# A change to a kernel

A Trainium2 kernel in raw Bass. Each change is traced through the code before it is run; then its result is given, and at the end why.

## The inputs

From the reference program:

~~~python
D_MODEL = 1024
BATCH = 1
SEQ = 1024
DEPTH = 1
DEC_BATCH = 1
DEC_SEQ = 64
PAST_LEN = 128
CHUNK = 64
SB_HEADS = 8
SB_HEAD_DIM = 128
SB_WIDTH = SB_HEADS * SB_HEAD_DIM
Q_BLOCK = 128
HG_HEADS = 8
HG_KEY_DIM = 128
HG_VAL_DIM = 128
HG_KEY_WIDTH = HG_HEADS * HG_KEY_DIM
HG_VAL_WIDTH = HG_HEADS * HG_VAL_DIM
HG_BLOCK = CHUNK // 4
LB_FLOOR = 1e-30
N_EXPERTS = 64
TOP_K = 8
N_GROUPS = 8
TOPK_GROUPS = 4
D_EXPERT = 256
D_SHARED = 256
ROUTE_SCALE = 2.5
EXPERT_BLOCK = 128
NEG_BIG = -1e9
ALPHA = (2 * DEPTH) ** 0.25
BETA = (8 * DEPTH) ** -0.25
LN_EPS = 1e-5
RMS_EPS = 1e-6
IN_SPLITS = (SB_WIDTH, SB_WIDTH, SB_WIDTH, HG_KEY_WIDTH, HG_KEY_WIDTH, HG_VAL_WIDTH, HG_VAL_WIDTH, D_MODEL, D_MODEL)
IN_WIDTH = sum(IN_SPLITS)
kernel_name = "stickbreak_hgrn2_moe_deepnorm_stream"
F32 = jnp.float32
_drawn_inputs = setup_inputs
def setup_inputs(seed: int = 0) -> dict:
    key = jax.random.key(seed)
    ks = jax.random.split(key, 24)
    def nrm(k, shape, scale):
        return jax.random.normal(k, shape, F32) * scale
    col_scale = jnp.asarray(np.concatenate(
        [np.full((s,), BETA if i in (2, 5) else 1.0, np.float32) for i, s in enumerate(IN_SPLITS)]))
    return {
        "x_prompt": nrm(ks[0], (BATCH, SEQ, D_MODEL), 1.0),
        "x_sample": nrm(ks[1], (DEC_BATCH, DEC_SEQ, D_MODEL), 1.0),
        "cache_sb_k": nrm(ks[2], (DEPTH, DEC_BATCH, PAST_LEN, SB_HEADS, SB_HEAD_DIM), 1.0),
        "cache_sb_v": nrm(ks[3], (DEPTH, DEC_BATCH, PAST_LEN, SB_HEADS, SB_HEAD_DIM), BETA),
        "state_hgrn": nrm(ks[4], (DEPTH, DEC_BATCH, HG_HEADS, HG_KEY_DIM, HG_VAL_DIM), 0.5),
        "ln_in_g": 1.0 + nrm(ks[5], (D_MODEL,), 0.02),
        "ln_in_b": nrm(ks[6], (D_MODEL,), 0.02),
        "w_in": nrm(ks[7], (DEPTH, D_MODEL, IN_WIDTH), D_MODEL ** -0.5) * col_scale,
        "w_out": nrm(ks[8], (DEPTH, SB_WIDTH, D_MODEL), SB_WIDTH ** -0.5 * BETA),
        "hg_norm": 1.0 + nrm(ks[9], (DEPTH, HG_VAL_DIM), 0.02),
        "hg_lb_logits": nrm(ks[10], (DEPTH, HG_KEY_WIDTH), 0.1),
        "ln1_g": 1.0 + nrm(ks[11], (DEPTH, D_MODEL), 0.02),
        "ln1_b": nrm(ks[12], (DEPTH, D_MODEL), 0.02),
        "w_router": nrm(ks[13], (DEPTH, D_MODEL, N_EXPERTS), D_MODEL ** -0.5),
        "router_bias": nrm(ks[14], (DEPTH, N_EXPERTS), 0.01),
        "w_exp_gate": nrm(ks[15], (DEPTH, N_EXPERTS, D_MODEL, D_EXPERT), D_MODEL ** -0.5),
        "w_exp_up": nrm(ks[16], (DEPTH, N_EXPERTS, D_MODEL, D_EXPERT), D_MODEL ** -0.5),
        "w_exp_down": nrm(ks[17], (DEPTH, N_EXPERTS, D_EXPERT, D_MODEL), D_EXPERT ** -0.5 * BETA),
        "w_sh_gate": nrm(ks[18], (DEPTH, D_MODEL, D_SHARED), D_MODEL ** -0.5),
        "w_sh_up": nrm(ks[19], (DEPTH, D_MODEL, D_SHARED), D_MODEL ** -0.5),
        "w_sh_down": nrm(ks[20], (DEPTH, D_SHARED, D_MODEL), D_SHARED ** -0.5 * BETA),
        "ln2_g": 1.0 + nrm(ks[21], (DEPTH, D_MODEL), 0.02),
        "ln2_b": nrm(ks[22], (DEPTH, D_MODEL), 0.02),
    }
def setup_inputs(seed=0):
    import zlib
    import numpy as np
    out = dict(_drawn_inputs(seed))
    spreads = {}
    factors = {'cache_sb_k': 3.578, 'state_hgrn': 8.0, 'hg_norm': 3.02, 'ln2_g': 2.749, 'ln2_b': 2.828}
    for name, (base, spread) in spreads.items():
        noise = np.random.default_rng([zlib.crc32(name.encode()), seed]).standard_normal(out[name].shape)
        drawn = base * np.exp(spread * noise) if base else spread * noise
        out[name] = __import__('jax').numpy.asarray(drawn.astype(out[name].dtype))
    for name, factor in factors.items():
        out[name] = (out[name] * factor).astype(out[name].dtype)
    return out
~~~

## The kernel

This version passes the check below. Parts that the changes do not touch are left out, as marked.

~~~python
from contextlib import ExitStack
import concourse.bass as bass
import numpy as np
from concourse import mybir
F32 = mybir.dt.float32
I32 = mybir.dt.int32
U32 = mybir.dt.uint32
F32R = mybir.dt.float32r
ACT = mybir.ActivationFunctionType
ALU = mybir.AluOpType
AX = mybir.AxisListType
P = 128
D = 1024
KT = D // P
# ... lines 15 to 17 left out
HEADS = 8
# ... lines 19 to 26 left out
SCALE = P ** -0.5
# ... lines 28 to 74 left out
def split_high(act, hi, x):
    return act.activation(hi, x, ACT.Copy)
# ... lines 77 to 91 left out
def build(nc, a, o):
    ctx = ExitStack()
    with ctx:
        def sb(name, shape, dt=F32):
            return ctx.enter_context(nc.sbuf_tensor(name, shape, dt))
# ... lines 97 to 105 left out
        before = sb("before", [P, P])
# ... lines 107 to 117 left out
        with ExitStack() as mix_ctx:
            def msb(name, shape, dt=F32):
                return mix_ctx.enter_context(nc.sbuf_tensor(name, shape, dt))
            xT = [msb(name, [P, KT, T], F32R) for name in ("xTh", "xTl")]
            woh, wol = (x[:, :, 0:D] for x in xT)
            with ExitStack() as c2:
# ... lines 124 to 127 left out
                small = c2.enter_context(nc.sbuf_tensor("small", [P, 2], F32))
# ... lines 129 to 139 left out
def constants(nc, ident, ones, before):
    with Phase(nc, "set_up") as (block, (set_up,)):
        @block.gpsimd
        def _(pool):
# ... lines 144 to 147 left out
            pool.affine_select(out=before[:, :], in_=before[:, :], compare_op=ALU.is_ge, fill=0.0, base=-1,
                               pattern=[[1, P]], channel_multiplier=-1).then_inc(set_up, 1)
            pool.affine_select(out=ident[:, :], in_=ident[:, :], compare_op=ALU.not_equal, fill=1.0, base=0,
                               pattern=[[-1, P]], channel_multiplier=1).then_inc(set_up, 1)
            pool.wait_ge(set_up, 5)
class Weights:
    def __init__(self, nc, name):
        self.nc, self.name = nc, name
    def __enter__(self):
        self.stack = ExitStack()
        self.raw = self.stack.enter_context(self.nc.sbuf_tensor(self.name + "_raw", [P, 2, KT, P], F32))
        self.high, self.low = (self.stack.enter_context(self.nc.sbuf_tensor(self.name + n, [P, 2, KT, P], F32R))
# ... lines 160 to 177 left out
class MixerSteps:
    def __init__(self):
        self.list, self.groups, self.last, self.at = [], [], [], {}
# ... lines 181 to 183 left out
        for h in range(HEADS):
            f, i, r = (self.three(x, h) for x in ("hf", "hi", "I"))
            n = self.three("N", h - 1) if h else [None] * 3
# ... lines 187 to 202 left out
        self.tail = self.add(self.three("N", HEADS - 1))
        self.count, done = [], [0, 0]
        for n, (kind, _, _) in enumerate(self.list):
            e = 0 if kind == "N" else n % 2
            done[e] += 1
            self.count.append((e, done[e]))
# ... lines 209 to 212 left out
    def add(self, entries):
        lo = len(self.list)
        for kind, h, i in entries:
            if kind in COLUMNS and i == 0:
                self.groups.append((kind, h))
                self.last.append(None)
            if kind in COLUMNS:
                self.last[self.groups.index((kind, h))] = len(self.list) + 1
            self.at[kind, h, i] = len(self.list)
            self.list.append((kind, h, i))
        return lo, len(self.list)
    def wait_evacuated(self, eng, sems, kind, h, n=3):
        need = {}
        for i in range(n):
            e, c = self.count[self.at[kind, h, i]]
# ... lines 228 to 230 left out
def mixer(nc, a, o, xn_d, st, xT, woh, wol, ps, ident, ones, before, trir, cap, masks, lbc, small, mT_d):
    S = MixerSteps()
    UN = attention_units()
    NU = len(UN)
    LEAD = 3
    NG = len(S.groups)
    base = 4
    Z, C, PB, OH, KE, SU = (0, 1), 2, (0, 1), 2, 3, 4
    XD = np.cumsum([0] + DIFFS).tolist()
    XE = np.cumsum([0] + EXPS).tolist()
    diag = [n for n, u in enumerate(UN) if u[5]]
    with ExitStack() as c:
        def sb(name, shape, dt=F32):
            return c.enter_context(nc.sbuf_tensor(name, shape, dt))
        w = c.enter_context(Weights(nc, "w_mix"))
        qT, kT, rT, bT, kh, tmp, lsa, hg, gh, gs, oT, osbT = (
            sb(n + "_m", [P, T]) for n in "qT kT rT bT kh tmp lsa hg gh gs oT osbT".split())
        hq = sb("hq_m", [P, 2, T])
        rs = hg
        vrow, krow, vi = (sb(n + "_m", [P, NT, P]) for n in "vrow krow vi".split())
        st_ = sb("states_m", [P, 4, P])
        aT, ke = sb("aT_m", [P, 2, P]), sb("ke_m", [P, 2, P])
        ckr, ckT, cv = (sb(n + "_m", [P, P]) for n in "ckr ckT cv".split())
        eb = sb("eb_m", [P, NT])
        with ExitStack() as attention_only:
            z, l = (attention_only.enter_context(nc.sbuf_tensor(n + "_m", [P, b, 512], F32)) for n, b in (("z", 5), ("l", 3)))
            sph, spl = (attention_only.enter_context(nc.sbuf_tensor(n + "_m", [P, 3, 512], F32R)) for n in ("sph", "spl"))
        with ExitStack() as entry_only:
            xr = entry_only.enter_context(nc.sbuf_tensor("xr_m", [P, 4, D], F32))
            g_in, b_in = (entry_only.enter_context(nc.sbuf_tensor(n + "_m", [P, D], F32)) for n in ("g_in", "b_in"))
            tri = entry_only.enter_context(nc.sbuf_tensor("tri", [P, 2, P], F32))
        x, pm = sb("x_m", [P, 2, NL + 1, 256]), sb("pm_m", [P, 2, NL + 1, P])
        qe = sb("qe_m", [P, T])
        epsc, hn = small[:, 0:1], small[:, 1:2]
        with Phase(nc, "arrived0 arrived1 rounded split mm_done act_read dve_read hn_in ck_in cv_in s_in v_out k_out s_out m_out "
# ... lines 266 to 278 stand in the diff
            CONSTANTS = 3 + 3 * NL + 2
            def turned_tile(part, t, b):
                m = rows(t)
                return (part[:, 4 * b:4 * b + 4, t * P:t * P + m],
                        ps[:, 2 * (t % 2) + b, :].rearrange("p (k n) -> p k n", k=4)[:, :, 0:m])
            PA, PD = 7, 5 + NT
            staged = [w.raw[:, 0, :, :].rearrange("p k n -> p (k n)"), w.raw[:, 1, :, :].rearrange("p k n -> p (k n)"),
                      qT[:, 0:D], kT[:, 0:D], rT[:, 0:D], hq[:, HEADS % 2, 0:D],
                      vrow[:, 0:KT, :].rearrange("p t c -> p (t c)"), krow[:, 0:KT, :].rearrange("p t c -> p (t c)")]
            projected = S.last[-1]
            EARLY = 4
            def destination(kind, h, i):
                if kind in ("V", "I", "K"):
                    rowbuf = {"V": vrow, "I": vi, "K": krow}[kind]
                    return rowbuf[:DEC, NT - 1, :] if i == 2 else rowbuf[:, 4 * i:4 * i + 4, :]
                if kind == "X":
                    return ckT[:, :]
                c0, cw = CHUNKS[i]
                if kind == "hq":
                    return hq[:, h % 2, c0:c0 + cw]
                return {"q": qT, "k": kT, "v": rT, "hf": bT, "hi": rT, "hg": hg, "gh": gh, "gs": gs, "N": rs}[kind][:, c0:c0 + cw]
            def source(n):
                kind, h, i = S.list[n]
                bank = 5 + n % 3
                if kind in ("V", "I", "K"):
                    return ps[:DEC, bank, 0:P] if i == 2 else ps[:, bank, :].rearrange("p (t c) -> p t c", t=4)
                if kind == "X":
                    return ps[:, bank, 0:P]
                return ps[:, bank, 0:CHUNKS[i][1]]
            def room_for(eng, kind, h, seen):
                if (kind, h) in seen or h == 0:
                    return
                seen.add((kind, h))
                if kind == "V":
                    eng.wait_ge(v_out, 32 * h)
                if kind == "K":
                    eng.wait_ge(k_out, 32 * h)
                if kind in ("hg", "gh"):
                    eng.wait_ge(merged, h)
                if kind == "gs":
                    eng.wait_ge(m_out, 16 * h)
            @block.sync
            def _(sp):
                def load(g):
# ... lines 323 to 326 left out
                    sp.dma_start(w.raw[:, g % 2, :, :], a["w_in"][0].rearrange("(k p) n -> p k n", p=P)[:, :, c0:c0 + P]) \
                        .then_inc(arrived[g % 2], 16)
# ... lines 329 to 340 left out
                def cache_keys_in(h):
                    if h:
                        sp.wait_ge(mm_done, S.at["X", h - 1, 0] + 1)
                    sp.dma_start(ckr[:, :], a["cache_sb_k"][0, 0, :, h, :]).then_inc(ck_in, 16)
                def cache_values_in(h):
                    if h:
                        sp.wait_ge(o_done, NU * h)
                    sp.dma_start(cv[:, :], a["cache_sb_v"][0, 0, :, h, :]).then_inc(cv_in, 16)
                def merged_out(h):
                    sp.wait_ge(merged, h + 1 if h < HEADS - 1 else HEADS - 1 + len(CHUNKS))
                    sp.dma_start(mT_d[:, h, :], gs[:, :]).then_inc(m_out, 16)
# ... lines 352 to 354 left out
                        sp.wait_ge(x_out[t % 4], 16 * (t // 4))
                        sp.wait_ge(turned, t - 3)
                    src = a["x_prompt"][0, t * P:t * P + m, :] if t < NT - 1 else a["x_sample"][0, :, :]
                    sp.dma_start(xr[:m, t % 4, :], src).then_inc(x_in[t % 4], 16)
                def x_store(t):
                    m = rows(t)
                    sp.wait_ge(xn_ready, t + 1)
                    sp.dma_start(xn_d[t * P:t * P + m, :], xr[:m, t % 4, :]).then_inc(x_out[t % 4], 16)
                x_load(0)
                x_load(1)
                sp.dma_start(g_in[:, :], a["ln_in_g"].partition_broadcast(P)).then_inc(par_in, 16)
                sp.dma_start(b_in[:, :], a["ln_in_b"].partition_broadcast(P)).then_inc(par_in, 16)
                x_load(2)
                load(0)
                x_load(3)
                load(1)
                with nc.allow_non_contiguous_dma(reason="a few numbers, once"):
                    sp.dma_start(hn, a["hg_norm"].rearrange("a c -> c a")).then_inc(hn_in, 16)
                    sp.dma_start(lbc[:, 0, :], a["hg_lb_logits"].rearrange("a (h c) -> c (a h)", c=P)).then_inc(lb_in, 16)
                cache_keys_in(0)
                cache_values_in(0)
                state_in(0)
                for t in range(NT):
                    x_store(t)
                    if t + 4 < NT:
                        x_load(t + 4)
                for g in range(2, NG):
                    load(g)
                    h, i = (g - base) // 9, (g - base) % 9
                    if g >= base and i == 3:
                        S.wait_evacuated(sp, read, "V", h)
                        rows_out(vrow, o[3], o[6], h, v_out)
                        S.wait_evacuated(sp, read, "K", h)
                        rows_out(krow, o[2], o[5], h, k_out)
                        if h:
                            states_out(h - 1)
# ... lines 391 to 401 stand in the diff
                sp.wait_ge(y_done, NT * (HEADS - 1))
                sp.wait_ge(v_out, 32 * HEADS)
                sp.wait_ge(k_out, 32 * HEADS)
                for k in range(HEADS):
                    sp.dma_start(staged[k], a["w_out"][0, k * P:(k + 1) * P, :]).then_inc(wo_in, 16)
                states_out(HEADS - 1)
                merged_out(HEADS - 1)
                sp.wait_ge(v_out, 32 * HEADS)
                sp.wait_ge(k_out, 32 * HEADS)
                sp.wait_ge(s_out, 32 * HEADS)
                sp.wait_ge(m_out, 16 * HEADS)
            @block.tensor
            def _(pe):
                def fill(span):
                    for n in range(*span):
                        kind, h, i = S.list[n]
                        if n >= 3:
                            e, cnt = S.count[n - 3]
                            pe.wait_ge(read[e], cnt)
                        bank = 5 + n % 3
                        if kind in COLUMNS:
                            g = S.groups.index((kind, h))
                            if i == 0:
                                pe.wait_ge(split, g + 1)
                            c0, cw = CHUNKS[i]
                            if n < S.pre[0] + 6:
                                pe.wait_ge(x_low, 2 * -(-(c0 + cw) // P))
                            for k in range(KT):
                                mm = split_product(pe, ps[:, bank, 0:cw], w.high[:, g % 2, k, :], w.low[:, g % 2, k, :],
                                                   xT[0][:, k, c0:c0 + cw], xT[1][:, k, c0:c0 + cw], k == 0, k == KT - 1)
                        elif kind == "N":
                            if i == 0 or h == HEADS - 1:
                                pe.wait_ge(squares, h + 1 + (i if h == HEADS - 1 else 0))
                            c0, cw = CHUNKS[i]
                            mm = pe.matmul(ps[:, bank, 0:cw], ones[:, :], rs[:, c0:c0 + cw], start=True, stop=True)
# ... lines 437 to 446 left out
                        mm.then_inc(mm_done, 1)
                def attention(h):
                    u0 = NU * h
                    def scores(n):
                        bank, j, qa, wd, c0, dg, first, last = UN[n]
# ... lines 452 to 468 left out
                    def sums(n):
# ... lines 470 to 472 left out
                        if n == 0 and h == 0:
                            pe.wait_ge(built, CONSTANTS)
# ... lines 475 to 554 left out
                            else:
                                pe.wait_ge(s_done, j)
                            mm = pe.matmul(ps[:, OH, off:off + m], st_[:, 2 if cn == NT - 1 else cn % 2, :], qe[:, c0:c0 + m],
                                           start=False, stop=True)
                        mm.then_inc(y_done, 1)
                        pe.wait_ge(ke_copied, j + 1)
                        if j:
                            pe.wait_ge(s_done, j)
                        pe.matmul(ps[:, SU, 0:P], ke[:m, j % 2, :], vi[:m, cn, :], start=True, stop=True).then_inc(su_done, 1)
                    fill(S.hgrn[h][0])
                    products(0)
                    for cn in range(NT):
                        if cn + 1 < NT:
                            products(cn + 1)
                        fill(S.hgrn[h][cn + 1])
                        outputs(cn)
                def turn(t):
                    m = rows(t)
                    pe.wait_ge(xn_ready, t + 1)
                    if t >= 2:
                        pe.wait_ge(x_low, 2 * (t - 1))
                    for k in range(KT):
                        mm = pe.transpose(ps[:, 2 * (t % 2) + k // 4, (k % 4) * P:(k % 4) * P + m], xr[:m, t % 4, k * P:(k + 1) * P],
                                          ident[:m, :m])
                    mm.then_inc(turned, 1)
                for t in range(NT):
                    turn(t)
                    if t in (3, 4, 6, 7):
                        n = (3, 4, 6, 7).index(t)
                        fill((n, n + 1))
                fill((4, S.pre[1]))
                for h in range(HEADS):
                    attention(h)
                    hgrn(h)
                fill(S.tail)
# ... lines 590 to 611 stand in the diff
                    act.wait_ge(oT_copied, 3 * (h + 1))
                    act.wait_ge(g_done, 2 * (h + 1))
                    act.activation(rs[:, :], oT[:, :], ACT.Square).then_inc(squares, 1)
                def roots(h):
                    S.wait_evacuated(act, read, "N", h)
                    act.activation(rs[:, :], rs[:, :], ACT.Exp, scale=-0.5).then_inc(root_ready, 1)
                def attention(h):
                    u0 = NU * h
                    def shape(n):
                        j, wd = UN[n][1], UN[n][3]
                        return (P if j < 0 else rows(j)), wd, (u0 + n) % 3
                    def front(n):
                        kr, wd, s = shape(n)
                        lt = l[:kr, s, 0:wd]
                        u = u0 + n
                        act.wait_ge(z_copied, u + 1)
                        if u >= 3:
                            act.wait_ge(lo_done, u - 2)
                        act.activation(lt, z[:kr, u % 5, 0:wd], ACT.Abs).then_inc(abs_done, 1)
                        act.wait_ge(abs_done, u + 1)
                        act.activation(lt, lt, ACT.Exp, scale=-1.0).then_inc(e_done, 1)
                        act.wait_ge(e_done, u + 1)
                        act.activation(lt, lt, ACT.Ln, bias=1.0).then_inc(l_done, 1)
                    def back(n):
                        kr, wd, s = shape(n)
                        u = u0 + n
                        act.wait_ge(arg_done, u + 1)
                        act.activation(z[:kr, u % 5, 0:wd], z[:kr, u % 5, 0:wd], ACT.Exp).then_inc(w_done, 1)
                    def turn(n, *args, **kw):
                        act.activation(*args, **kw).then_inc(pa, 1)
                        act.wait_ge(pa, PA * h + n)
                    for n in range(LEAD):
                        front(n)
                    for n in range(NU + 1):
                        if n + LEAD < NU:
# ... lines 647 to 652 left out
                        if n == 2:
# ... lines 654 to 657 left out
                            turn(2, tmp[:, :], tmp[:, :], ACT.Exp, scale=-1.0)
                            turn(3, tmp[:, :], tmp[:, :], ACT.Ln, bias=1.0)
                        if n == 5:
                            act.wait_ge(pd, PD * h + 1)
                            if h == 0:
                                act.wait_ge(lb_dve, 9)
                            turn(4, tmp[:, :], bT[:, :], ACT.Abs, bias=lbc[:, 2, h:h + 1])
                            turn(5, tmp[:, :], tmp[:, :], ACT.Exp, scale=-1.0)
                            turn(6, tmp[:, :], tmp[:, :], ACT.Ln, bias=1.0)
                        if n == 6 and h:
                            roots(h - 1)
                        if n == 8:
                            act.wait_ge(pd, PD * h + 3)
                            turn(7, kh[:, :], kh[:, :], ACT.Exp, bias=lbc[:, 3, h:h + 1])
                def hgrn(h):
# ... lines 673 to 683 left out
                    def keys_out(cn):
# ... lines 685 to 688 left out
                        act.activation(ke[:m, j % 2, :], ps[:m, KE, 0:P], ACT.Copy).then_inc(ke_copied, 1)
# ... lines 690 to 699 left out
                    for cn in range(NT):
# ... lines 701 to 715 left out
                        if cn in (3, 7, 8):
                            b, width = cn // 4 * 512 if cn < 8 else SEQ, DEC if cn == 8 else 512
                            act.wait_ge(y_done, NT * h + cn + 1)
                            act.activation(oT[:, b:b + width], ps[:, OH, 0:width], ACT.Copy).then_inc(oT_copied, 1)
                def high(t):
                    act.wait_ge(turned, t + 1)
                    for b in range(2):
                        split_high(act, *turned_tile(xT[0], t, b)).then_inc(x_high, 1)
                for t in range(NT):
# ... lines 725 to 728 left out
                    if t >= 2:
                        high(t - 2)
                    act.wait_ge(shift_ready, t + 1)
                    act.activation(xr[:m, t % 4, :], xr[:m, t % 4, :], ACT.Identity, scale=stt[:, 16:17], bias=stt[:, 17:18]).then_inc(normed, 1)
                    if t in (7, 8):
                        evacuate(t - 7, t - 6)
                high(NT - 2)
                high(NT - 1)
                log_set()
                act.wait_ge(lb_dve, 1)
                act.activation(lbc[:, 2, :], lbc[:, 1, :], ACT.Exp).then_inc(lb_act, 1)
                evacuate(2, 6)
                act.wait_ge(lb_dve, 5)
                act.activation(lbc[:, 2, :], lbc[:, 0, :], ACT.Ln, scale=2.0 ** LN_SHIFT).then_inc(lb_act, 1)
                act.wait_ge(lb_dve, 6)
                act.activation(lbc[:, 3, :], lbc[:, 1, :], ACT.Ln).then_inc(lb_act, 1)
# ... lines 745 to 755 left out
                for i, (c0, cw) in enumerate(CHUNKS):
                    evacuate(S.tail[0] + i, S.tail[0] + i + 1)
                    act.wait_ge(act_read, S.count[S.tail[0] + i][1])
                    act.activation(rs[:, c0:c0 + cw], rs[:, c0:c0 + cw], ACT.Exp, scale=-0.5).then_inc(root_ready, 1)
                act.wait_ge(wo_in, 16 * HEADS)
                act.wait_ge(mm_done, projected)
                for k in range(EARLY, HEADS):
                    act.wait_ge(wo_high, k)
                    split_high(act, woh[:, k, :], staged[k]).then_inc(wo_high, 1)
            @block.vector
            def _(dve):
                seen = set()
                def evacuate(lo, hi):
                    for n in range(lo, hi):
                        kind, h, i = S.list[n]
                        if S.count[n][0] != 1:
                            continue
                        dve.wait_ge(mm_done, n + 1)
                        room_for(dve, kind, h, seen)
                        if kind == "q":
                            dve.tensor_scalar(destination(kind, h, i), source(n), SCALE, None, ALU.mult).then_inc(dve_read, 1)
                        else:
                            dve.tensor_copy(destination(kind, h, i), source(n)).then_inc(dve_read, 1)
# ... lines 779 to 967 left out
                def scale(t):
# ... lines 969 to 985 left out
                dve.memset(tri[:, :, :], 1.0).then_inc(memo, 1)
                dve.memset(masks[:, :, :], 1.0).then_inc(memo, 1)
                dve.memset(small[:, 0:1], RMS_EPS).then_inc(memo, 1)
                for t in range(NT):
# ... lines 990 to 992 left out
                    scale(t)
# ... lines 994 to 997 left out
                gain(NT - 1)
                low(NT - 2)
                low(NT - 1)
                lb = Chain(dve, lb_dve)
                dve.wait_ge(lb_in, 16)
                lg = lbc[:, 0, :]
                lb(dve.tensor_tensor(lbc[:, 1, :], lg, lg, ALU.subtract))
                evacuate(2, 6)
                dve.wait_ge(lb_act, 1)
                lb(dve.reciprocal(lbc[:, 0, :], lbc[:, 2, :]))
                lb(dve.tensor_tensor(lbc[:, 0, :], lbc[:, 0, :], lbc[:, 2, :], ALU.mult))
                lb(dve.tensor_tensor(lbc[:, 0, :], lbc[:, 0, :], lbc[:, 0, :], ALU.subtract))
                lb(dve.tensor_scalar(lbc[:, 0, :], lbc[:, 0, :], LB_FLOOR, None, ALU.max))
                lb(dve.tensor_scalar(lbc[:, 1, :], lbc[:, 0, :], -1.0, 1.0, ALU.mult, ALU.add))
                dve.wait_ge(lb_act, 2)
                lb(dve.tensor_scalar(lbc[:, 0, :], lbc[:, 2, :], -LN_SHIFT * LN2, None, ALU.add))
                dve.wait_ge(lb_act, 3)
                lb(dve.tensor_scalar(lbc[:, 2, :], lbc[:, 0, :], -1.0, None, ALU.mult))
                dve.wait_ge(built, CONSTANTS)
                lb(dve.tensor_scalar(cap[:, :], before[:, :], 1e30, -1e30, ALU.mult, ALU.add))
                evacuate(6, S.pre[1])
                silu_queries(0)
                for h in range(HEADS):
                    attention(h)
                    hgrn(h)
                last_merge()
                for k in range(EARLY, HEADS):
                    dve.wait_ge(wo_high, k + 1)
                    split_low(dve, wol[:, k, :], staged[k], woh[:, k, :]).then_inc(wo_low, 1)
            @block.gpsimd
            def _(pool):
                g = 0
                def split_due(done):
                    nonlocal g
                    while g < NG and (g < 2 or S.last[g - 2] <= done):
# ... lines 1033 to 1040 stand in the diff
                    if i == 0:
                        pool.wait_ge(oT_copied, 3 * (h + 1))
                        pool.wait_ge(g_done, 2 * (h + 1))
                        if h == 0:
                            pool.wait_ge(hn_in, 16)
                        pool.tensor_scalar(gh[:, :], gh[:, :], hn, None, ALU.mult).then_inc(u_raw, 1)
                        pool.wait_ge(u_raw, 3 * h + 1)
                        pool.tensor_tensor(gh[:, :], gh[:, :], oT[:, :], ALU.mult).then_inc(u_raw, 1)
                    if i == 1:
                        pool.wait_ge(root_ready, h + 1)
                        pool.wait_ge(u_raw, 3 * h + 2)
                        pool.tensor_tensor(gh[:, :], gh[:, :], rs[:, :], ALU.mult).then_inc(u_raw, 1)
                    if i == 2:
                        pool.wait_ge(u_raw, 3 * h + 3)
                        pool.tensor_tensor(gs[:, :], gs[:, :], gh[:, :], ALU.add).then_inc(merged, 1)
                def attention(h):
                    u0 = NU * h
                    for n in range(NU):
                        split_due(S.attn[h][max(n - LEAD + 1, 0)][0])
                        j, wd = UN[n][1], UN[n][3]
                        kr = P if j < 0 else rows(j)
                        u = u0 + n
                        s = u % 3
                        pool.wait_ge(sp_done, u + 1)
                        if u >= 3:
                            pool.wait_ge(c_done, u - 1)
                        high, low = sph[:kr, s, 0:wd], spl[:kr, s, 0:wd]
                        pool.tensor_copy(high, l[:kr, s, 0:wd]).then_inc(hi_done, 1)
                        pool.wait_ge(hi_done, u + 1)
                        split_low(pool, low, l[:kr, s, 0:wd], high).then_inc(lo_done, 1)
                        if h and n in (3, 10, 11):
                            merge(h - 1, (3, 10, 11).index(n))
                def hgrn(h):
                    def times(p):
                        c0, cw = PARTS[p]
# ... lines 1076 to 1094 left out
                    for cn in range(NT):
# ... lines 1096 to 1098 left out
                        if cn == 6 and h == HEADS - 1:
                            pool.wait_ge(wo_in, 16 * HEADS)
                            pool.wait_ge(mm_done, projected)
# ... lines 1102 to 1120 left out
                def keep(ap, at, pattern, cm):
                    nonlocal n
                    pool.affine_select(out=ap, in_=ap, compare_op=ALU.is_ge, fill=0.0, base=at, pattern=pattern,
                                       channel_multiplier=cm).then_inc(built, 1)
                    n += 1
                    pool.wait_ge(built, n)
# ... lines 1127 to 1132 left out
                pool.wait_ge(memo, 3)
                keep(tri[:, 0, :], 0, [[-1, P]], 1)
                keep(tri[:, 1, :], -1, [[1, P]], -1)
                pool.tensor_copy(trir[:, :, :], tri[:, :, :]).then_inc(built, 1)
# ... lines 1137 to 1151 left out
def bridge(nc, a, ps, ident, ones, before, st, woh, wol, mT_d, xn_d, h2_d, ys_d, tok_d, plan_d, gates_d, only_d, dest_d, picks_d,
           pairs_d, step_d, limit_d, place, order):
    FILL = SLOTS // P
    with ExitStack() as c:
        def sb(name, shape, dt=F32):
            return c.enter_context(nc.sbuf_tensor(name, shape, dt))
# ... lines 1158 to 1192 left out
        with Phase(nc, "r_in par_in m_in0 m_in1 x_in0 x_in1 m_high m_low mm_done sum_done dve_s var_ready root_ready scaled y_ready "
                       "stored0 stored1 t_done h_copied r_done s_done chosen_done routed pos_done slot_read dest_done sent filled "
                       "w_in g_done u_done sl_done h_done d_done y_left y_right yo0 yo1 pooled cleared spare_out cnt_done ranked ordered planned kept") as (
                block, (r_in, par_in, m_in0, m_in1, x_in0, x_in1, m_high, m_low, mm_done, sum_done, dve_s, var_ready, root_ready,
# ... lines 1197 to 1202 left out
            @block.sync
# ... lines 1204 to 1255 left out
            @block.tensor
            def _(pe):
                def project(t, b):
# ... lines 1259 to 1266 left out
                    mm.then_inc(mm_done, 1)
# ... lines 1268 to 1305 left out
                def gate_up(n):
# ... lines 1307 to 1317 left out
                    for wt, bank, done in ((wg, G, g_done), (wu, U, u_done)):
# ... lines 1319 to 1323 left out
                        mm.then_inc(done, 1)
# ... lines 1325 to 1370 left out
            @block.vector
            def _(dve):
                ch = Chain(dve, dve_s)
                def sums(t):
# ... lines 1375 to 1377 left out
                    for b in range(2):
                        half = y[:m, t % 2, cols(b)]
                        dve.wait_ge(mm_done, 2 * t + b + 1)
# ... lines 1381 to 1386 left out
                def scale(t):
# ... lines 1388 to 1512 left out
                for t in range(NT):
                    sums(t)
                    scale(t)
# ... lines 1516 to 1536 left out
            @block.scalar
            def _(act):
                def evacuate(t):
                    m = rows(t)
                    act.wait_ge(t_done, t + 1)
                    for b in range(2):
                        act.activation(xT[:, 4 * b:4 * b + 4, t * P:t * P + m],
                                       ps[:, TB + b, :].rearrange("p (k n) -> p k n", k=4)[:, :, 0:m], ACT.Copy).then_inc(h_copied, 1)
# ... lines 1545 to 1561 left out
                def rows_out(t):
# ... lines 1563 to 1568 left out
                    act.activation(ys[:m, t % 2, cols(0)], ps[:m, G, :], ACT.Copy).then_inc(y_left, 1)
                    act.wait_ge(d_done, 2 * t + 2)
                    act.activation(ys[:m, t % 2, cols(1)], ps[:m, U, :], ACT.Copy).then_inc(y_right, 1)
                def high(t):
                    m = rows(t)
                    act.wait_ge(m_in[t % 2], 16 * (t // 2 + 1))
                    if t >= 2:
                        act.wait_ge(mm_done, 2 * (t - 1))
                    split_high(act, mh[:, t % 2, :, 0:m], mT[:, t % 2, :, 0:m]).then_inc(m_high, 1)
# ... lines 1578 to 1582 left out
                high(0)
                high(1)
                for t in range(NT):
                    if t >= 1 and t + 1 < NT:
                        high(t + 1)
# ... lines 1588 to 1616 left out
            @block.gpsimd
            def _(pool):
# ... lines 1619 to 1638 left out
                pool.iota(tokens[:, :], pattern=[[P, NT]], base=0, channel_multiplier=1).then_inc(pooled, 1)
                pool.iota(numi[:, :], pattern=[[1, NE]], base=0, channel_multiplier=0).then_inc(pooled, 1)
                pool.iota(rowi[:, :], pattern=[[0, 1]], base=0, channel_multiplier=1).then_inc(pooled, 1)
# ... lines 1642 to 1647 left out
                pool.affine_select(out=earlier[:, :, :], in_=earlier[:, :, :], compare_op=ALU.is_ge, fill=0.0, base=-1,
# ... lines 1649 to 1659 left out
def experts(nc, a, ps, ident, tok_d, h2_d, ys_d, place, order, bufs):
# ... lines 1661 to 1668 left out
    with ExitStack() as c:
        def sb(name, shape, dt=F32):
            return c.enter_context(nc.sbuf_tensor(name, shape, dt))
# ... lines 1672 to 1684 left out
        with Phase(nc, "cleared gu_part gu_sum g_in0 g_in1 u_in0 u_in1 d_in0 d_in1 idx_ready x_in0 x_in1 t_done x_high x_low gh gl uh ul dh dl "
                       "g_done u_done s_done h_s h_high h_done d_done y_ready back_ready w_ready st0 st1 tb_in numbered tb_f tbT_done tab_s sp_s") as (block, (
# ... lines 1687 to 1690 left out
            high, low = (gh, uh, dh), (gl, ul, dl)
            GATE, UP, DOWN = range(3)
            def source(n, e):
                return a[n][0, bass.ds(e, 1), :, :].rearrange("o (k p) n -> p (o k) n", p=P)
            def high_part(act, which, e):
                arrived, raw, hi = ((g_in, wg, wgh), (u_in, wu, wuh), (d_in, wd, wdh))[which]
                act.wait_ge(arrived[e % 2], 16 * (e // 2 + 1))
                if e:
                    act.wait_ge(*((d_done, 2 * upto[e]) if which == DOWN else ((g_done, u_done)[which], e)))
                split_high(act, hi[:, :, :], raw[:, e % 2, :, :]).then_inc(high[which], 1)
            def low_part(dve, which, e):
                raw, hi, lo = ((wg, wgh, wgl), (wu, wuh, wul), (wd, wdh, wdl))[which]
                dve.wait_ge(high[which], e + 1)
                split_low(dve, lo[:, :, :], raw[:, e % 2, :, :], hi[:, :, :]).then_inc(low[which], 1)
# ... lines 1705 to 1713 left out
            @block.sync
            def _(sp):
                names = ("w_exp_gate", "w_exp_up", "w_exp_down")
                expert = {e: e for e in range(STATIC)}
                def load(which, e):
                    arrived, raw = ((g_in, wg), (u_in, wu), (d_in, wd))[which]
                    if e not in expert:
                        expert[e] = sp.value_load(order[0:1, e:e + 1], min_val=0, max_val=NE - 1)
                    sp.dma_start(raw[:, e % 2, :, :], source(names[which], expert[e])).then_inc(arrived[e % 2], 16)
# ... lines 1723 to 1735 left out
            @block.gpsimd
            def _(pool):
                pool.iota(rowi[:, :], pattern=[[0, 1]], base=0, channel_multiplier=1).then_inc(numbered, 1)
# ... lines 1739 to 1776 left out
            @block.tensor
            def _(pe):
# ... lines 1779 to 1789 left out
                def gate_up(e):
                    cap = PLACE_CAP[e]
                    pe.wait_ge(x_low, upto[e + 1])
                    for which, wh, wl, bank, done in ((GATE, wgh, wgl, GB, g_done), (UP, wuh, wul, UB, u_done)):
# ... lines 1794 to 1805 left out
                        mm.then_inc(done, 1)
# ... lines 1807 to 1837 left out
            @block.scalar
            def _(act):
                def x_high_part(e):
                    act.wait_ge(t_done, e + 1)
                    for hi, _, src in transposed(e):
                        split_high(act, hi, src).then_inc(x_high, 1)
                def copy_rows(e):
                    b = e % 2
                    act.activation(wcol[:, b, :], tabw[:, e:e + 1, :].rearrange("p a j -> p (a j)"), ACT.Copy).then_inc(w_ready, 1)
                    act.wait_ge(w_ready, e + 1)
                    for n in range(2 * tiles[e]):
# ... lines 1849 to 1853 left out
                        act.activation(yo[:m, b, j, q * 512:(q + 1) * 512], ps[:m, DB[n], :], ACT.Copy,
                                       scale=wcol[:m, b, j:j + 1]).then_inc(y_ready, 1)
# ... lines 1856 to 1876 left out
            @block.vector
# ... lines 1878 to 1933 left out
def late_slots(nc, tok_d, dest_d, picks_d, pairs_d, step_d, limit_d):
    with ExitStack() as c:
        def sb(name, shape, dt=F32):
            return c.enter_context(nc.sbuf_tensor(name, shape, dt))
# ... lines 1938 to 1941 left out
        pf, df, before = (sb(n, [P, NT * TOPK]) for n in ("lpf", "ldf", "lbefore"))
        hot, prod = sb("lhot", [P, TOPK, NE]), sb("lprod", [P, TOPK, NE])
        with Phase(nc, "lin numbered ldve placed lout", ("lout",)) as (block, (lin, numbered, ldve, placed, lout)):
            @block.sync
# ... lines 1946 to 1950 left out
            @block.vector
# ... lines 1952 to 1974 left out
            @block.tensor
            def _(pe):
                pe.wait_ge(placed, 1)
            @block.scalar
            def _(act):
                act.wait_ge(placed, 1)
            @block.gpsimd
            def _(pool):
                last_slot = pool.to_reg(SLOTS - 1)
                pool.iota(numi[:, :], pattern=[[1, NE]], base=0, channel_multiplier=0).then_inc(numbered, 1)
# ... lines 1985 to 1992 left out
def overflow(nc, a, ps, ident, h2_d, ys_d, tok_d, plan_d, gates_d, only_d, dest_d, picks_d, pairs_d, step_d, limit_d, bufs):
    wg, wu, wd, xg, sl, yo = bufs
    with ExitStack() as c:
        idx = c.enter_context(nc.sbuf_tensor("oidx", [P, 2], U32))
        gr, on, pr = (c.enter_context(nc.sbuf_tensor(n, [P, NE], F32)) for n in ("ogr", "oon", "opr"))
# ... lines 1998 to 2003 left out
        with nc.Fori(0, OVB) as i:
            with nc.If(i < total):
                with Phase(nc, "oin ocl ox ot ocp ogu os oh od osc oy oout", ("ox", "oout")) as (block, (
                        oin, cleared, ox, ot, ocp, ogu, os_, oh, od, osc, oy, oout)):
                    first = NE * CAP + i * P
                    @block.sync
# ... lines 2010 to 2016 left out
                    @block.gpsimd
# ... lines 2018 to 2033 left out
                    @block.tensor
# ... lines 2035 to 2051 left out
                    @block.scalar
                    def _(act):
                        act.wait_ge(ot, 1)
                        act.activation(xgT[:, 0, :, 0:P], ps[:, 0:2, :].rearrange("p b (k n) -> p (b k) n", n=P), ACT.Copy).then_inc(ocp, 1)
                        act.wait_ge(ogu, 1)
                        act.activation(sl[:, 0:2 * P], ps[:, 2, 0:2 * P], ACT.Silu).then_inc(os_, 1)
                    @block.vector
# ... lines 2059 to 2073 left out
def combine(nc, a, o, ys_d, h2_d):
    with ExitStack() as c:
# ... lines 2076 to 2081 left out
        with Phase(nc, "par_in x_in0 x_in1 x_in2 x_in3 x_in4 x_in5 x_in6 x_in7 x_in8 eps_set summed centre spread_ready root_ready inverted "
                       "gained y_ready stored") as (block, (
# ... lines 2084 to 2086 left out
            @block.sync
# ... lines 2088 to 2101 left out
            @block.vector
# ... lines 2103 to 2128 left out
            @block.scalar
            def _(act):
                act.wait_ge(eps_set, 1)
                for t in range(NT):
# ... lines 2133 to 2135 left out
                    act.activation(mean[:m, col], total[:m, col], ACT.Copy, scale=-1.0 / D).then_inc(centre, 1)
                    act.wait_ge(centre, t + 1)
                    act.activation(sq[:m, t % 2, :], ys[:m, t, :], ACT.Square, bias=mean[:m, col], accum_out=spread[:m, col]).then_inc(spread_ready, 1)
                    act.wait_ge(spread_ready, t + 1)
                    act.activation(root[:m, col], spread[:m, col], ACT.Sqrt, scale=1.0 / D, bias=eps[:m, :]).then_inc(root_ready, 1)
# ... lines 2141 to 2158 left out
~~~

## The check

Each version is built for the chip and then run in the instruction-level simulator with its race detector on. The run must end, and the outputs must be finite and agree with the reference within bounds. A version can fail by a data race, a semaphore race, a deadlock, NaN or inf, wrong values, a read of memory that it has not written, or a refusal by the build. The simulator fills memory that was never written with NaN and refuses most reads of bytes that still belong to an earlier tile.

## Change 1, to the kernel above

~~~diff
--- before.py
+++ after.py
@@ -266,13 +266,13 @@
                        "z_done abs_done e_done l_done z_copied sp_raw sp_done hi_done lo_done c_done arg_raw arg_done w_done o_done "
                        "osb_copied pa pd diff_done exp_done eb_done qe_exp qe_done x_done p_done masked a_done ke_done ke_copied "
                        "y_done oT_copied su_done s_done sg_done silu_done g_done squares root_ready u_raw merged wo_in wo_high wo_low last_s par_in xr0 xr1 xr2 xr3 var_ready rstd_ready entry_s shift_ready normed scaled xn_ready turned x_high x_low xs0 xs1 xs2 xs3 "
-                       "memo built lb_in lb_act lb_dve") as (block, (
+                       "memo built lb_in lb_act lb_dve high_ready") as (block, (
                 arrived0, arrived1, rounded, split, mm_done, act_read, dve_read, hn_in, ck_in, cv_in, s_in, v_out, k_out, s_out, m_out,
                 z_done, abs_done, e_done, l_done, z_copied, sp_raw, sp_done, hi_done, lo_done, c_done, arg_raw, arg_done, w_done, o_done,
                 osb_copied, pa, pd, diff_done, exp_done, eb_done, qe_exp, qe_done, x_done, p_done, masked, a_done, ke_done, ke_copied,
                 y_done, oT_copied, su_done, s_done, sg_done, silu_done, g_done, squares, root_ready, u_raw, merged, wo_in, wo_high, wo_low, last_s,
                 par_in, xr0, xr1, xr2, xr3, var_ready, rstd_ready, entry_s, shift_ready, normed, scaled, xn_ready, turned, x_high, x_low,
-                xs0, xs1, xs2, xs3, memo, built, lb_in, lb_act, lb_dve)):
+                xs0, xs1, xs2, xs3, memo, built, lb_in, lb_act, lb_dve, high_ready)):
             read = (act_read, dve_read)
             arrived = (arrived0, arrived1)
             x_in, x_out = (xr0, xr1, xr2, xr3), (xs0, xs1, xs2, xs3)
@@ -391,11 +391,10 @@
                             state_in(h)
                         if h + 1 < HEADS:
                             cache_keys_in(h + 1)
-                    if g >= base and i == 4:
-                        if h:
-                            merged_out(h - 1)
-                        if h + 1 < HEADS:
-                            cache_values_in(h + 1)
+                    if g >= base and i == (5 if h + 1 < HEADS else 4) and h:
+                        merged_out(h - 1)
+                    if g >= base and i == 6 and h + 1 < HEADS:
+                        cache_values_in(h + 1)
                 sp.wait_ge(split, NG)
                 sp.wait_ge(o_done, NU * HEADS)
                 sp.wait_ge(mm_done, S.at["I", HEADS - 1, 2] + 1)
@@ -590,22 +589,34 @@
             @block.scalar
             def _(act):
                 seen = set()
+                rounded_next = base
                 def log_set():
                     act.preload_act_table_set("natural_log_exp_and_others")
+                def round_weights(done):
+                    nonlocal rounded_next
+                    while rounded_next < NG and S.last[rounded_next - 2] <= done:
+                        g = rounded_next
+                        act.wait_ge(arrived[g % 2], 16 * (g // 2 + 1))
+                        act.wait_ge(mm_done, S.last[g - 2])
+                        split_high(act, w.high[:, g % 2, :, :], w.raw[:, g % 2, :, :]).then_inc(high_ready, 1)
+                        rounded_next += 1
                 def evacuate(lo, hi):
                     for n in range(lo, hi):
-                        kind, h, i = S.list[n]
-                        if S.count[n][0] != 0:
-                            continue
-                        act.wait_ge(mm_done, n + 1)
-                        if kind == "N":
-                            act.activation(destination(kind, h, i), source(n), ACT.Ln, scale=1.0 / P, bias=epsc).then_inc(act_read, 1)
-                            continue
-                        room_for(act, kind, h, seen)
-                        if kind == "q":
-                            act.activation(destination(kind, h, i), source(n), ACT.Copy, scale=SCALE).then_inc(act_read, 1)
-                        else:
-                            act.activation(destination(kind, h, i), source(n), ACT.Copy).then_inc(act_read, 1)
+                        evacuate_one(n)
+                        round_weights(n + 1)
+                def evacuate_one(n):
+                    kind, h, i = S.list[n]
+                    if S.count[n][0] != 0:
+                        return
+                    act.wait_ge(mm_done, n + 1)
+                    if kind == "N":
+                        act.activation(destination(kind, h, i), source(n), ACT.Ln, scale=1.0 / P, bias=epsc).then_inc(act_read, 1)
+                        return
+                    room_for(act, kind, h, seen)
+                    if kind == "q":
+                        act.activation(destination(kind, h, i), source(n), ACT.Copy, scale=SCALE).then_inc(act_read, 1)
+                    else:
+                        act.activation(destination(kind, h, i), source(n), ACT.Copy).then_inc(act_read, 1)
                 def sigmoid(out, in_):
                     act.activation(out, in_, ACT.Sigmoid).then_inc(sg_done, 1)
                 def squares_of(h):
@@ -1033,8 +1044,11 @@
                         pool.wait_ge(arrived[g % 2], 16 * (g // 2 + 1))
                         if g >= 2:
                             pool.wait_ge(mm_done, S.last[g - 2])
-                        pool.tensor_copy(w.high[:, g % 2, :, :], w.raw[:, g % 2, :, :]).then_inc(rounded, 1)
-                        pool.wait_ge(rounded, g + 1)
+                        if g < base:
+                            pool.tensor_copy(w.high[:, g % 2, :, :], w.raw[:, g % 2, :, :]).then_inc(rounded, 1)
+                            pool.wait_ge(rounded, g + 1)
+                        else:
+                            pool.wait_ge(high_ready, g - base + 1)
                         split_low(pool, w.low[:, g % 2, :, :], w.raw[:, g % 2, :, :], w.high[:, g % 2, :, :]).then_inc(split, 1)
                         g += 1
                 def merge(h, i):
~~~

### Trace

1. The diff, hunk by hunk.
- Hunk 1: adds the semaphore `high_ready` to the mixer phase's name string and tuple.
- Hunk 2 (SyncE): `merged_out(h - 1)` moves from `i == 4` to `i == 5`, and stays at `i == 4` for the last head; `cache_values_in(h + 1)` moves from `i == 4` to `i == 6`. Touches `merged`, `m_out`, `o_done`, `cv_in`, `gs`, `cv`, `mT_d`.
- Hunk 3 (ScalarE): new `round_weights` writes `w.high[:, g % 2]` from `w.raw[:, g % 2]` for groups `g >= 4`, waits on `arrived` and `mm_done`, increments `high_ready`. It is called after every step of `evacuate`.
- Hunk 4 (GpSimd): the copy into `w.high` stays for `g < 4`; later groups wait on `high_ready` before `split_low`.

2. Names and operands. `high_ready` is last in both the string and the tuple, so positions agree. The new instruction is `act.activation(hi, x, ACT.Copy)` from float32 SBUF to float32r SBUF, shape [128, 8, 128], 4096 bytes per partition. `split_high(act, woh[:, k, :], staged[k])` and `high_part` are the same builder call with the same dtype pair, which the build accepts. No buffer is added.

3. Counts of `high_ready`. ScalarE starts at `rounded_next = 4`. Group 4 raises the count to 1 and GpSimd waits for `4 - 4 + 1 = 1`; group 40 gives 37 and the wait is 37; group `NG - 1` gives `NG - 4`, the last wait. ScalarE is the only incrementer, the increment sits on the activation itself, and the Trainium skill, "PSUM — Partial Sum Buffer", states that ScalarE's queue is strict FIFO and that an engine-attached update fires on completion. Each value names one group. `rounded` still counts 1 to 4 for `g` 0 to 3 and then stops.

4. Does another line wait on `rounded` above 4? No printed line does. The body of `load(g)`, lines 323 to 326, is left out. The printed `sp.wait_ge(split, NG)` guards the reuse of `w.raw` as `staged`, and `split` is incremented as before.

5. Hazards on `w.high[:, g % 2]`. The earlier reader on TensorE is group `g - 2`, whose last step increments `mm_done` to `S.last[g - 2]`; `act.wait_ge(mm_done, S.last[g - 2])` covers it. The earlier reader on GpSimd is `split_low` of `g - 2`. TensorE waited `split >= g - 1` before that group's first matmul, so the same `mm_done` wait lies behind it. For `g = 4` and `5` the earlier writer was GpSimd's copy, ordered by `rounded`, then `split`, then `mm_done`. The new readers: GpSimd waits `high_ready`, TensorE waits `pe.wait_ge(split, g + 1)`, which follows it.

6. Hazards on `w.raw[:, g % 2]`. The read waits `16 * (g // 2 + 1)`: 48 on `arrived0` for `g = 4`, 48 on `arrived1` for `g = 5`, 64 on `arrived0` for `g = 6`. `load(g + 2)` into the same slot depends on the slot's release, which lies after this read when the release is `split`, so no second increment can fill the count early. That release line is among those left out.

7. Is every group rounded? `round_weights(n + 1)` runs for each `n`, including steps that VectorE evacuates, because the early `return` sits in `evacuate_one`. The printed calls are `evacuate(0, 1)`, `evacuate(1, 2)`, `evacuate(2, 6)` and the tail. The `while` catches up on any backlog. With three steps per column group, group 4 becomes due at the step that ends group 2, well before TensorE can need it, provided ScalarE walks the list in TensorE's order, which the counts in `S.count` already require. `last` holds `None` only while a group is being added.

8. Can ScalarE block on `mm_done`? At step `n = S.last[g - 2] - 1` it waits for `mm_done >= n + 1`. For an even `n` it has waited for that value already. For an odd `n` the wait is new. TensorE's step `n` needs the evacuation of `n - 3`, an even step that ScalarE issued earlier, and `split` for group `g - 2`, whose rounding is earlier on ScalarE, or on GpSimd for `g - 2 < 4`. TensorE may also need attention work from ScalarE placed before that `fill`; the spans pair with ScalarE's `evacuate` calls on lines left out.

9. Can ScalarE block on `arrived`? This is the main suspicion, since ScalarE now depends on SyncE's queue. `load(g)` is issued behind all waits of trip `g - 1`. ScalarE rounds `g` once group `g - 2` ends, so each wait in trip `g - 1` must be met by ScalarE work before that point.
- `cache_values_in(h + 1)` waits `o_done >= NU * (h + 1)`, the end of attention `h`. At `i == 4` it would block the load of group `i = 5`, needed once group `i = 3` ends. At `i == 6` it blocks `i = 7`, needed once `i = 5` ends, two groups later.
- `merged_out(h - 1)` waits `merged >= h`, raised by `merge(h - 1, 2)` at unit 11 of attention `h`, after `roots(h - 1)` at `n == 6`. It now blocks `i = 6`, needed once `i = 4` ends.
- The `i == 3` waits are unchanged: evacuation of `V` and `K` of head `h` and `states_out(h - 1)`, blocking `i = 4`, needed once `i = 2` ends.
Which groups fall in which attention unit is set on lines 187 to 202, left out. Both moves go in the direction that loosens this new dependence.

10. Do the later positions create the opposite cycle? `room_for` holds the evacuation of `gs` for head `h` until `m_out >= 16 * h`. `merged_out(h - 1)` is issued after `load` of `i = 5`, which needs the slot of `i = 3` released, hence only the end of group `i = 1` and GpSimd's progress. The `gs` evacuation would have to precede that to close a cycle; the printed lines do not place it. `cv` for head `h + 1` arrives at `i == 6` of block `h`, and its overwrite is still guarded by `sp.wait_ge(o_done, NU * h)`.

11. Trip counts on SyncE. With 4 groups before the per-head blocks and 9 per head, the special case `else 4` indicates a short last block. For `h` 1 to 6 `merged_out` fires at `i = 5`, for `h = 7` at `i = 4`, a trip the earlier code reached. That gives seven stores plus `merged_out(HEADS - 1)`, so `m_out` ends at 128, the final wait. `cache_values_in` fires for heads 1 to 7 at `i = 6` of blocks 0 to 6, which are full since a later block follows. For `g` 2 and 3, `g >= base` is false.

12. Values and neighbours. `w.low` is formed from `raw` and the `high` actually stored, so high plus low still represents the weight whichever engine rounds. The neighbours on ScalarE, among them PSUM evacuations and attention activations, are on other buffers. The Trainium skill, "ScalarE: Activation LUTs", states that copy is in every table set, so the loaded exp and ln set is undisturbed.

13. Weighing. No printed line shows a race, a bad count or an illegal operand. The riskiest new access is ScalarE's write of `w.high[:, g % 2]`, closed by `act.wait_ge(mm_done, S.last[g - 2])`. The remaining risk is a deadlock through SyncE's queue in steps 9 and 10, which the printed lines do not establish. The version is expected to pass.

Verdict before the run: it passes the check (chance of passing: 66 in 100).

### Result

The version passed the check.

## Why change 1 passed

A near version failed with a semaphore race:

~~~text
SemaphoreRace: Activation (I-9133) increments semaphore 103:rounded from 4 to 5 and is not ordered after Pool (I-14976)'s wait for it >= 4, which can be met by Pool (I-14974) (incremented it to 4) and also by this update: on hardware the wait may pass after either.
~~~

From that version to this one:

~~~diff
--- before.py
+++ after.py
@@ -267,5 +267,5 @@
                        "osb_copied pa pd diff_done exp_done eb_done qe_exp qe_done x_done p_done masked a_done ke_done ke_copied "
                        "y_done oT_copied su_done s_done sg_done silu_done g_done squares root_ready u_raw merged wo_in wo_high wo_low last_s par_in xr0 xr1 xr2 xr3 var_ready rstd_ready entry_s shift_ready normed scaled xn_ready turned x_high x_low xs0 xs1 xs2 xs3 "
-                       "memo built lb_in lb_act lb_dve") as (block, (
+                       "memo built lb_in lb_act lb_dve high_ready") as (block, (
                 arrived0, arrived1, rounded, split, mm_done, act_read, dve_read, hn_in, ck_in, cv_in, s_in, v_out, k_out, s_out, m_out,
                 z_done, abs_done, e_done, l_done, z_copied, sp_raw, sp_done, hi_done, lo_done, c_done, arg_raw, arg_done, w_done, o_done,
@@ -273,5 +273,5 @@
                 y_done, oT_copied, su_done, s_done, sg_done, silu_done, g_done, squares, root_ready, u_raw, merged, wo_in, wo_high, wo_low, last_s,
                 par_in, xr0, xr1, xr2, xr3, var_ready, rstd_ready, entry_s, shift_ready, normed, scaled, xn_ready, turned, x_high, x_low,
-                xs0, xs1, xs2, xs3, memo, built, lb_in, lb_act, lb_dve)):
+                xs0, xs1, xs2, xs3, memo, built, lb_in, lb_act, lb_dve, high_ready)):
             read = (act_read, dve_read)
             arrived = (arrived0, arrived1)
@@ -599,5 +599,5 @@
                         act.wait_ge(arrived[g % 2], 16 * (g // 2 + 1))
                         act.wait_ge(mm_done, S.last[g - 2])
-                        split_high(act, w.high[:, g % 2, :, :], w.raw[:, g % 2, :, :]).then_inc(rounded, 1)
+                        split_high(act, w.high[:, g % 2, :, :], w.raw[:, g % 2, :, :]).then_inc(high_ready, 1)
                         rounded_next += 1
                 def evacuate(lo, hi):
@@ -1047,5 +1047,7 @@
                         if g < base:
                             pool.tensor_copy(w.high[:, g % 2, :, :], w.raw[:, g % 2, :, :]).then_inc(rounded, 1)
-                        pool.wait_ge(rounded, g + 1)
+                            pool.wait_ge(rounded, g + 1)
+                        else:
+                            pool.wait_ge(high_ready, g - base + 1)
                         split_low(pool, w.low[:, g % 2, :, :], w.raw[:, g % 2, :, :], w.high[:, g % 2, :, :]).then_inc(split, 1)
                         g += 1
~~~

The place most open to failure is the signal that `w.high` is ready, because two engines now produce it: GpSimd for groups 0 to 3, ScalarE from group 4 on.

In the near version ScalarE's `split_high(...)` ended in `.then_inc(rounded, 1)` and GpSimd ran `pool.wait_ge(rounded, g + 1)` for every group. The message names Pool's wait for `rounded >= 4` (I-14976), which is `g = 3`, and Activation's increment from 4 to 5 (I-9133), which fits group 4. That rounding waits for `arrived0 >= 48` and for `mm_done` at the end of group 2. The `mm_done` wait implies only `split >= 3`, and group 3 uses the other slot. No printed line puts it after GpSimd's copy of group 3 (I-14974). With `rounded` at 3, ScalarE's increment could supply the fourth count, and `split_low` would read `w.high[:, 1]` with nothing proving GpSimd's copy of group 3 complete; on a chip not run.

The rule behind the message: an increment that could meet a wait in place of one that the wait counts must be ordered after that wait or after the increments it counts. This version keeps it with `.then_inc(high_ready, 1)` and `pool.wait_ge(high_ready, g - base + 1)`, where ScalarE alone increments, while `rounded` has GpSimd alone and stops at 4. In the earlier kernel GpSimd was also the only incrementer of `rounded`.

The trace in hindsight. The forecast was right. Step 3 decided it: `high_ready` has ScalarE as its one incrementer, and the counts hold (group 4 gives 1, group 40 gives 37). Step 10 is false where it says that the load of `i = 5` needs only the end of group `i = 1` and GpSimd's progress: GpSimd's `split_low` of `i = 3` now waits on ScalarE's `high_ready`, and on SyncE that load also stands behind the `i == 3` waits. Step 9's list of those waits leaves out `state_in(h)` and `cache_keys_in(h + 1)`, which the diff prints. Steps 4, 6, 7, 8, 9, 10 and 11 rested on left-out lines: the body of `load(g)`, the group order, the size of the steps and blocks. Step 6 guessed that `split` releases the slot. The pass settles, for the simulator, that no wait needs `rounded` above 4, that SyncE's moved waits close no cycle with ScalarE, and that the float32r output builds. The chip was not run.

To carry over. When part of a counted job moves from one engine to another, list every incrementer of the semaphore that announces it and test each waited value at the handover, here group 3 to group 4. A value that either engine's increment can supply does not name the buffer the waiter needs.
